# Residual block with S5 and HGRN sequence mixers and gated MLP

A Trainium2 kernel in Tile, and a series of changes to it. Each change is traced through the code, then its result is given.

The kernel splits weights and activations into high and low float32r parts and forms each projection tile from three matmuls per 128-row block of the weights, accumulated in one PSUM bank. For each head, `main_steps` issues the projections, and the generators `hgrn_mix` and `s5_half` are stepped between them by the tables `MIX0`, `MIX1`, `S5A` and `S5B`, with `step(g, 99)` running whatever is left. `hgrn_mix` treats a half sequence as four chunks of 128 tokens: it builds decay-scaled keys in `Kb` and queries in `Qb`, forms scores in `psc`, copies them under the causal mask `cmask` into a zeroed tile of `sTs`, and sums values and carried state into `po`. Its working tiles come from tag `hh` with `NHH` slots, and its PSUM tiles from tag `sm`. Semaphores follow from tracked reads and writes of tiles, and a slot is reused once the last reader of its tile is done; the gated MLP over `NP` pairs of column blocks closes the block.

## The inputs

The reference program's inputs, by name, type and shape:

~~~text
x: float32 [1, 1024, 1024]
meta_tokens: float32 [16, 1024]
mix_norm_g: float32 [1, 1024]
w_in: float32 [1, 1024, 7168]
ssm_lambda_re: float32 [1, 64, 64]
ssm_lambda_im: float32 [1, 64, 64]
ssm_log_dt: float32 [1, 64]
ssm_b_re: float32 [1, 64, 64, 16]
ssm_b_im: float32 [1, 64, 64, 16]
ssm_c_re: float32 [1, 64, 16, 64]
ssm_c_im: float32 [1, 64, 16, 64]
ssm_d: float32 [1, 1024]
ssm_w_glu: float32 [1, 1024, 1024]
w_ssm_proj: float32 [1, 1024, 1024]
hgrn_lb_logits: float32 [2, 1024]
hgrn_norm_g: float32 [1, 128]
w_hgrn_proj: float32 [1, 1024, 1024]
w_out: float32 [1, 1024, 1024]
ffn_norm_g: float32 [1, 1024]
w_up: float32 [1, 1024, 5632]
conv_w: float32 [1, 3, 5632]
conv_b: float32 [1, 5632]
w_down: float32 [1, 2816, 1024]
final_norm_g: float32 [1024]
~~~

## The kernel

This version passes the check below. Parts that the changes do not touch are left out, as marked.

~~~python
import math
from contextlib import ExitStack
import concourse.bass as bass
import concourse.tile as tile
from concourse import mybir
from concourse.masks import make_identity
from concourse._compat import with_exitstack
F32 = mybir.dt.float32
F32R = mybir.dt.float32r
I32 = mybir.dt.int32
U8 = mybir.dt.uint8
BF16 = mybir.dt.bfloat16
AF = mybir.ActivationFunctionType
ALU = mybir.AluOpType
MUL, ADD, SUB, MAX, MIN = ALU.mult, ALU.add, ALU.subtract, ALU.max, ALU.min
DRAM = bass.MemoryType.DRAM
PSUM = bass.MemoryType.PSUM
P = 128
D = 1024
NK = D // P
NM = 16
NT = D + NM
T0 = 14
N1 = NT - T0
FF = 2816
NF = FF // P
EPS = 1e-6
TC = 8
NC = NT // TC
NTL = [(0, 344), (344, 344), (688, 352)]
N1L = [(0, 342), (342, 342), (684, 342)]
HB = 528
NPO = (0, 2, 4, 5)
NJ0 = 2
NHH = 12
KN = 640
NGATE = (3, 1, 1, 1, 1, 1, 1, 1, 6)
NWARM = 9
MAGIC = 12582912.0
# ... lines 40 to 49 left out
):
    nc = tc.nc
    WQ = nc.sync
    V, S, G, PE, SY = nc.vector, nc.scalar, nc.gpsimd, nc.tensor, nc.sync
    def tt(e, o, a, b, op):
        e.tensor_tensor(out=o, in0=a, in1=b, op=op)
    def ts(e, o, a, s1, op0, s2=None, op1=None):
        if op1 is None:
            e.tensor_scalar(out=o, in0=a, scalar1=s1, scalar2=None, op0=op0)
        else:
            e.tensor_scalar(out=o, in0=a, scalar1=s1, scalar2=s2, op0=op0, op1=op1)
    def stt(e, o, a, s, b, op0, op1):
        e.scalar_tensor_tensor(out=o, in0=a, scalar=s, in1=b, op0=op0, op1=op1)
    def act(o, i, f, **kw):
        S.activation(out=o, in_=i, func=f, **kw)
    def scan(o, a, b, init, op0, op1):
        V.tensor_tensor_scan(out=o, data0=a, data1=b, initial=init, op0=op0, op1=op1)
    def bc(ap, ax, shape):
        return ap.unsqueeze(ax).to_broadcast(shape)
    const = ctx.enter_context(tc.tile_pool(name="const", bufs=1))
    wpool = ctx.enter_context(tc.tile_pool(name="wpool", bufs=2))
    psums = [tc.alloc_tile_pool(name="psum1", bufs=1, space=PSUM)]
    dram = ctx.enter_context(tc.tile_pool(name="dram", bufs=1, space=DRAM))
    def cst(shape, name, dt=F32):
        return const.tile(shape, dt, name=name)
    def pj():
        return psums[-1].tile([P, 512], F32, tag="pj", name="pj", bufs=7 if len(psums) == 1 else 3)
    def sm():
        return psums[-1].tile([P, 512], F32, tag="sm", name="sm", bufs=1 if len(psums) == 1 else 5)
    phase1 = ExitStack()
    phase1.enter_context(tc.manual_schedule())
    ident = cst([P, P], "ident")
    make_identity(nc, ident)
    ones1 = cst([P, 1], "ones1")
    G.memset(ones1, 1.0)
    g1s, g2s = cst([P, NK], "g1s"), cst([P, NK], "g2s")
    SY.dma_start(g1s, g1)
    def rsqrt(y, v, t, h):
        ts(V, y.bitcast(I32), v.bitcast(I32), 1, ALU.logical_shift_right)
        ts(V, y.bitcast(I32), y.bitcast(I32), -1.0, MUL, float(0x5F3759DF), ADD)
        ts(V, h, v, -0.5, MUL)
        for _ in range(3):
            tt(V, t, y, y, MUL)
            tt(V, t, t, h, MUL)
            stt(V, y, t, 1.5, y, ADD, MUL)
    def token_rstd(acc, n, dst, pool):
        nt = (n + P - 1) // P
        last = n - (nt - 1) * P
        ps = sm()
        for i in range(nt):
            m = min(P, n - P * i)
            for j, a in enumerate(acc):
                PE.matmul(
                    ps[:m, i : i + 1], a[:, P * i : P * i + m], ones1, start=(j == 0), stop=(j == len(acc) - 1)
                )
        v, y, t, h = (pool.tile([P, 9], F32, name=f"tr{j}_{n}", tag=f"tr{j}") for j in range(4))
# ... lines 106 to 110 left out
        for b in range(0, n, 512):
            w = min(512, n - b)
            ps = sm()
            for i in range(b // P, (b + w + P - 1) // P):
                m = min(P, n - P * i)
                o = P * i - b
                PE.matmul(
                    ps[:, o : o + m], y[:m, i : i + 1].to_broadcast([m, P]), ident[:m, :m], start=True, stop=True
                )
            S.copy(out=dst[:, b : b + w], in_=ps[:, :w])
            yield
    def step(g, n=1):
        for _ in range(n):
            next(g, None)
    def load_raw(src):
        raw = wpool.tile([P, NK, P], F32, tag="wr", name="wr")
        WQ.dma_start(raw, src)
        return raw
    def load_w(src):
        return split_w(load_raw(src))
    def split_w(raw):
        hi = wpool.tile([P, NK, P], F32R, tag="wh", name="wh")
        lo = wpool.tile([P, NK, P], F32R, tag="wl", name="wl")
        S.copy(out=hi, in_=raw)
        tt(V, lo, raw, hi.bitcast(F32), SUB)
        return hi, lo
    def proj_tile(hl, ah, al, off, s, l):
        hi, lo = hl
        ps = pj()
        n = 0
        for k in range(NK):
            for w, x in ((hi, ah), (hi, al), (lo, ah)):
                PE.matmul(
                    ps[:, :l], w[:, k, :], x[:, k, off + s : off + s + l], start=(n == 0), stop=(n == 3 * NK - 1)
                )
                n += 1
        return ps[:, :l]
    def proj_steps(src, ah, al, off, tiles, evac):
        hl = load_w(src)
        for s, l in tiles:
            evac(proj_tile(hl, ah, al, off, s, l), s, l)
            yield
    def proj(*a):
        for _ in proj_steps(*a):
            pass
    slot_a = tc.alloc_tile_pool(name="slot_a", bufs=1, side="right")
    ah = slot_a.tile([P, NK, NT], F32R, name="ah")
    al = slot_a.tile([P, NK, NT], F32R, name="al")
    u_d = [dram.tile([P, TC, NC], F32, name=f"u_d{b}") for b in range(NK)]
    y_d = [dram.tile([P, TC, NC - 1], F32, name=f"y_d{b}") for b in range(NK)]
    yb_d = [dram.tile([P, N1], F32, name=f"yb_d{b}") for b in range(NK)]
    ga_d = [dram.tile([P, N1], F32, name=f"ga_d{b}") for b in range(2 * NK)]
    t_d = [dram.tile([P, 32, NC], F32, name=f"t_d{i}") for i in range(3)]
    ap_d = dram.tile([TC, 2, 64, 64], F32, name="ap_d")
    s5c = tc.alloc_tile_pool(name="s5c", bufs=1)
    XK = s5c.tile([P, 64, 9], F32, name="XK")
    YK = s5c.tile([P, 64, 9], F32, name="YK")
    X2 = s5c.tile([P, 64], F32, name="X2")
    Y2 = s5c.tile([P, 64], F32, name="Y2")
    r8 = s5c.tile([P, 64], F32, name="r8")
    mV = s5c.tile([P, HB], BF16, name="mV")
    mC = s5c.tile([P, HB], BF16, name="mC")
    mE = s5c.tile([P, HB], BF16, name="mE")
    cmask = s5c.tile([P, P], U8, name="cmask")
    lbs = s5c.tile([P, 2, NK], F32, name="lbs")
    c0 = s5c.tile([P, NK], F32, name="c0")
    c1 = s5c.tile([P, NK], F32, name="c1")
    hgh = s5c.tile([P, 1], F32, name="hgh")
    dds = s5c.tile([16, 64], F32, name="dds")
    p1 = tc.alloc_tile_pool(name="p1", bufs=1, side="right")
    p0 = tc.alloc_tile_pool(name="p0", bufs=1)
    accs = [p0.tile([P, NT], F32, name=f"acc{i}") for i in range(2)]
    rstd = p0.tile([P, NT], F32, name="rstd")
    def masks():
        for m, starts in ((mV, [(0, 32)]), (mC, []), (mE, [(31, 32)])):
            G.memset(m, 0.0)
            for a, st in starts:
                G.memset(m[:, 0:512].rearrange("p (a b) -> p a b", b=st)[:, :, a : a + 1], 1.0)
        G.memset(mV[:, 512:513], 1.0)
        G.memset(mV[:, 16:528].rearrange("p (a b) -> p a b", b=128)[:, :, 0:1], 1.0)
        G.memset(mC[:, 0:1], 1.0)
        G.memset(mC[:, 16:528].rearrange("p (a b) -> p a b", b=128)[:, :, 0:1], 1.0)
        G.memset(mE[:, 16:528].rearrange("p (a b) -> p a b", b=128)[:, :, 127:128], 1.0)
        G.memset(mE[:, 15:16], 1.0)
        cmf = p1.tile([P, P], F32, name="cmf")
        G.memset(cmf, 1.0)
        G.affine_select(
            out=cmf, in_=cmf, pattern=[[-1, P]], compare_op=ALU.is_ge, fill=0.0, base=0, channel_multiplier=1
        )
        V.tensor_copy(out=cmask, in_=cmf)
    def small_consts():
        SY.dma_start(lbs, lbl)
        SY.dma_start(hgh, hgn)
        SY.dma_start(dds, dd)
        yield
        ts(V, hgh, hgh, 0.5, MUL)
        df = p1.tile([P, NK], F32, name="lbdf")
        tt(V, df, lbs[:, 0, :], lbs[:, 1, :], SUB)
        act(df, df, AF.Tanh, scale=0.5)
        ts(V, df, df, 0.5, MUL, 0.5, ADD)
        ts(V, c0, df, 0.5, MUL, 0.5, ADD)
        ts(V, c1, df, -0.5, MUL, 0.5, ADD)
    def cmul(e, orr, oi, ar, ai, br, bi, t1, t2):
        tt(e, t1, ar, br, MUL)
        tt(e, t2, ai, bi, MUL)
        tt(e, orr, t1, t2, SUB)
        tt(e, t1, ar, bi, MUL)
        tt(e, t2, ai, br, MUL)
        tt(e, oi, t1, t2, ADD)
    def s5_params():
        W = 160
        def pt(name):
            return p1.tile([P, W], F32, name=name)
        EP = p1.tile([P, 8, 2, 32], F32, name="EP")
# ... lines 225 to 272 left out
        yield
        L2, L1, L3 = slice(0, 64), slice(64, 128), slice(128, 160)
        e = [(cs[:, L3], sn[:, L3])]
        w1, w2 = h2[:, 0:32], h2[:, 32:64]
        for i in range(10):
            c, s = e[-1]
            if i < 2:
                nx = p1.tile([P, 2, 32], F32, name=f"ex{i}")
                oc, os_ = nx[:, 0, :], nx[:, 1, :]
            else:
                oc, os_ = EP[:, i - 2, 0, :], EP[:, i - 2, 1, :]
            tt(V, w1, c, c, MUL)
# ... lines 285 to 299 left out
        pw = p1.tile([P, 2, 9, W], F32, name="pw")
        t1 = p1.tile([P, 4, W], F32, name="pt1")
        t2 = p1.tile([P, 4, W], F32, name="pt2")
# ... lines 303 to 307 left out
        for m in (1, 2, 4):
            br = bc(pw[:, 0, m, :], 1, [P, m, W])
            bi = bc(pw[:, 1, m, :], 1, [P, m, W])
            cmul(
                V, pw[:, 0, m + 1 : 2 * m + 1, :], pw[:, 1, m + 1 : 2 * m + 1, :], pw[:, 0, 1 : m + 1, :],
# ... lines 313 to 331 left out
        LO, HI = slice(0, 64), slice(64, 128)
# ... lines 333 to 345 left out
        apw = p1.tile([64, 2, TC, 64], F32, name="apw")
# ... lines 347 to 353 left out
    def s5_tables(EP, a, e):
        tC = tb.tile([P, 16, NC], F32, name=f"tC{a}")
        tS = tb.tile([P, 16, NC], F32, name=f"tS{a}")
        t1 = tb.tile([P, 16, 32], F32, name=f"t1{a}")
        t2 = tb.tile([P, 16, 32], F32, name=f"t2{a}")
# ... lines 359 to 382 left out
    def by_j(t):
        return t.rearrange("p (c j) -> p c j", j=TC)
    uts = [p1.tile([P, TC, NC], F32, tag="ut", name="ut", bufs=3) for _ in range(2)]
    def part(ut, s, l):
        return ut.rearrange("p j c -> p c j")[:, s // TC : (s + l) // TC, :]
    warm = accs[1][:, 0:256].bitcast(BF16)
# ... lines 389 to 392 left out
    def w3(pool, n):
        return [pool.tile([P, NK, P], d, tag=t, name=t, bufs=n) for t, d in (("wr", F32), ("wh", F32R), ("wl", F32R))]
    def banks():
        return [pj() for _ in NTL]
    w01 = [w3(p0, 1), w3(wpool, 2)]
    pss = [banks(), banks()]
    xrs = [p0.tile([P, NT], F32, name=f"xr{k}") for k in range(NK)]
    def chunk(w3_, pst, k):
        raw, hi, lo = w3_
        for n, (w, x) in enumerate(((hi, ah), (lo, ah), (hi, al))):
            for ps, (s, l) in zip(pst, NTL):
                PE.matmul(
                    ps[:, :l], w[:, k, :], x[:, k, s : s + l], start=(k == 0 and n == 0), stop=(k == NK - 1 and n == 2)
                )
    def b01(i, k):
        chunk(w01[i], pss[i], k)
    def evac_u(ut, pst):
        for ps, (s, l) in zip(pst, NTL):
            S.copy(out=part(ut, s, l), in_=by_j(ps[:, :l]))
    def split_into(w3_):
        raw, hi, lo = w3_
        S.copy(out=hi, in_=raw)
        tt(V, lo, raw, hi.bitcast(F32), SUB)
    def square(k):
        on_pool = k in (0, 2, 4)
        a = accs[0 if on_pool else 1]
        d = a if k < 2 else p0.tile([P, NT], F32, tag="sq", name="sq", bufs=2)
        if on_pool:
            tt(G, d, xrs[k], xrs[k], MUL)
        else:
            act(d, xrs[k], AF.Square)
        if k > 1:
            tt(G if on_pool else V, a, a, d, ADD)
    def x_cols(k):
        return NTL if k < 2 else [(0, NT)]
# ... lines 428 to 468 left out
    def scale_out(i):
        u0 = uts[i].rearrange("p j c -> p c j")
        tt(V, u0, u0, by_j(rstd), MUL)
        SY.dma_start(u_d[i], uts[i])
    def renorm(k):
        S.copy(out=ah[:, k, :], in_=xrs[k])
        tt(V, al[:, k, :], xrs[k], ah[:, k, :].bitcast(F32), SUB)
# ... lines 476 to 489 left out
    for i in (2, 3):
        uts.append(p1.tile([P, TC, NC], F32, tag="ut", name="ut", bufs=3))
# ... lines 492 to 497 left out
    def u_tile(b, ut, s, l):
        S.copy(out=part(ut, s, l), in_=by_j(proj_tile(hl, ah, al, 0, s, l)))
    hpa = tc.alloc_tile_pool(name="hpa", bufs=1, reuse_waits="tile")
    tb = tc.alloc_tile_pool(name="tb", bufs=1, side="right")
    step(consts)
    for b in range(4, NK):
        if b > 4:
            hl = load_w(wi[b])
        ut = p1.tile([P, TC, NC], F32, tag="ut", name="ut", bufs=3)
# ... lines 507 to 513 left out
    def full(h, name):
        return hps[h % 2].tile([P, NT + 1], F32, tag="hf", name=name, bufs=4)
    def half(name):
        return hps[1].tile([P, HB], F32, tag="hh", name=name, bufs=NHH)
    def ev_copy(dst):
        def f(ps, s, l):
            S.copy(out=dst[:, s : s + l], in_=ps)
        return f
    def ev_tanh(dst):
        def f(ps, s, l):
            act(dst[:, s : s + l], ps, AF.Tanh, scale=0.5)
        return f
    def hgrn_proj_in(h, st):
        vT, f, q, gt = (full(h, n) for n in ("vT", "f", "q", "gt"))
        st.extend((q, f, vT, gt))
        def ev_silu(ps, s, l):
            th = hpa.tile([P, 342], F32, tag="hs", name="th", bufs=3)
            act(th, ps, AF.Tanh, scale=0.5)
            S.copy(out=gt[:, s : s + l], in_=ps)
            stt(V, gt[:, s : s + l], th, 1.0, gt[:, s : s + l], ADD, MUL)
        yield from proj_steps(wi[24 + h], ah, al, 0, NTL, ev_copy(vT))
        yield from proj_steps(wi[16 + h], ah, al, 0, NTL, ev_tanh(f))
        G.memset(f[:, NT : NT + 1], 0.0)
        act(f[:, 0:NT], f[:, 0:NT], AF.Identity, scale=c1[:, h : h + 1], bias=c0[:, h : h + 1])
        yield from proj_steps(wi[8 + h], ah, al, T0, N1L, ev_copy(q))
        yield from proj_steps(wi[32 + h], ah, al, T0, N1L, ev_silu)
    def chunks(ap):
        return ap.rearrange("p (n b) -> p n b", n=4)
    def o_norm(po, n, m, gt, cols, carry_o0=None):
        ss = hps[1].tile([P, 4], F32, tag="n0", name="ss", bufs=2)
# ... lines 544 to 546 left out
        y, t, hh = (hps[1].tile([P, 4], F32, tag=f"n{j}", name=f"n{j}", bufs=2) for j in (1, 2, 3))
        ts(V, ss[:m, :n], ss[:m, :n], 1.0 / P, MUL, EPS, ADD)
        rsqrt(y[:m, :n], ss[:m, :n], t[:m, :n], hh[:m, :n])
        on = half("on")
        tt(
            V, on[:m, : n * P].rearrange("p (n b) -> p n b", n=n), po[:m, : n * P].rearrange("p (n b) -> p n b", n=n),
            bc(y[:m, :n], 2, [m, n, P]), MUL,
        )
        def fin():
            pb = sm()
            for i in range(n):
                PE.transpose(pb[:, i * m : (i + 1) * m], on[:m, i * P : (i + 1) * P], ident[:m, :m])
            g = gt[:, cols : cols + n * m]
            stt(V, g, pb[:, : n * m], hgh, g, MUL, MUL)
        return fin
    def hgrn_mix(h, hh, carry, q, f, vT, gt):
        if True:
            x0 = 512 * hh
            fx = f[:, x0 : x0 + HB]
            k, Vp, Wp, Cp = half("k"), half("V"), half("W"), half("C")
# ... lines 567 to 570 left out
            vtok = half("vtok")
            pv = sm()
            for n in range(4):
                PE.transpose(pv[:, n * P : (n + 1) * P], vT[:, x0 + 16 + n * P : x0 + 16 + (n + 1) * P], ident)
            S.copy(out=vtok[:, 0:512], in_=pv)
            yield
            q4 = q[:, x0 + 2 : x0 + 514].rearrange("p (a b) -> p a b", b=32)
            V4 = Vp[:, 16:528].rearrange("p (a b) -> p a b", b=32)
            W4 = Wp[:, 16:528].rearrange("p (a b) -> p a b", b=32)
            Rt, Qb, ko = half("R"), half("Qb"), half("ko")
            R4 = Rt[:, 0:512].rearrange("p (a b) -> p a b", b=32)
            Q4 = Qb[:, 0:512].rearrange("p (a b) -> p a b", b=32)
            V.reciprocal(out=R4[:, :, 0:16], in_=W4[:, :, 0:16])
            V.reciprocal(out=R4[:, :, 16:32], in_=V4[:, :, 16:32])
            K6 = Kb[:, 0 : 4 * KN].rearrange("p (n i w) -> p n i w", n=4, w=160)
            def by32(ap):
                return ap.rearrange("p (n i w) -> p n i w", n=4, w=32)
            tt(V, K6[:, :, :, 0:32], by32(k[:, 0:512]), by32(Wp[:, 0:512]), MUL)
            K4 = Kb[:, 16 : 16 + 4 * KN].rearrange("p (n e) -> p n e", n=4)
            V3 = chunks(Vp[:, 16:528])
            for i in (1, 2, 3):
                w = 32 * i - 16
# ... lines 593 to 595 left out
                )
            ko3 = chunks(ko[:, 0:512])
            tt(
                V, ko3[:, :, 0:112], K4[:, :, 384 : 384 + 112], V3[:, :, 127:128].to_broadcast([P, 4, 112]), MUL,
            )
            tt(V, ko3[:, :, 112:128], chunks(k[:, 16:528])[:, :, 112:128], chunks(Wp[:, 16:528])[:, :, 112:128], MUL)
            yield
            tt(V, K6[:, :, :, 32:48], by32(k[:, 16:528])[:, :, :, 16:32], by32(Rt[:, 0:512])[:, :, :, 16:32], MUL)
            tt(V, Q4[:, :, 0:16], q4[:, :, 0:16], R4[:, :, 0:16], MUL)
            tt(V, Q4[:, :, 16:32], q4[:, :, 16:32], V4[:, :, 16:32], MUL)
            pk = sm()
            nn = 4 if hh == 0 else 3
            for n in range(nn):
                PE.transpose(pk[:, n * P : (n + 1) * P], ko[:, n * P : (n + 1) * P], ident)
            kot = half("kot")
            S.copy(out=kot[:, : nn * P], in_=pk[:, : nn * P])
            if hh == 0:
                m0 = hps[1].tile([P, 4], F32, tag="m0", name="m0", bufs=1)
                V.reciprocal(out=m0[:, 0:2], in_=Wp[:, 14:16])
                tt(V, m0[:, 2:4], m0[:, 0:2], q[:, 0:2], MUL)
                p0 = sm()
                PE.transpose(p0[:16, 0:P], vT[:, 0:16], ident)
                PE.transpose(p0[:16, P : 2 * P], Kb[:, 0:16], ident)
                PE.matmul(p0[:16, 2 * P : 2 * P + 2], Kb[:, 0:16], m0[:, 2:4], start=True, stop=True)
                vk0 = hps[1].tile([16, 2 * P], F32, tag="vk0", name="vk0", bufs=1)
                S.copy(out=vk0, in_=p0[:16, 0 : 2 * P])
                s0 = hps[1].tile([16, 2], F32, tag="s0", name="s0", bufs=1)
                tt(V, s0, p0[:16, 2 * P : 2 * P + 2], m16, MUL)
                po0 = sm()
                PE.matmul(po0[:, P : 2 * P], vk0[:, P : 2 * P], vk0[:, 0:P], start=True, stop=True)
                PE.matmul(po0[:2, 0:P], s0, vk0[:, 0:P], start=True, stop=True)
            yield
            pp = sm()
            for n in range(nn):
                PE.matmul(
                    pp[:, n * P : (n + 1) * P], kot[:, n * P : (n + 1) * P], vtok[:, n * P : (n + 1) * P], start=True,
                    stop=True,
                )
            St = half("St")
            if hh == 0:
                S.copy(out=St[:, 0:P], in_=po0[:, P : 2 * P])
                o_norm(po0, 1, 2, gt, 0)()
            else:
                V.tensor_copy(out=St[:, 0:P], in_=carry)
            for n in range(nn):
                dst = carry if n == 3 else St[:, (n + 1) * P : (n + 2) * P]
                x = 16 + n * P + 127
                stt(V, dst, St[:, n * P : (n + 1) * P], Cp[:, x : x + 1], pp[:, n * P : (n + 1) * P], MUL, ADD)
            tt(V, Cp[:, 16:528], Cp[:, 16:528], q[:, x0 + 2 : x0 + 514], MUL)
            psc = sm()
            for n in range(4):
                for i in range(4):
                    e = 16 + KN * n + 128 * i
                    q0 = n * P + 32 * i
                    PE.matmul(
                        psc[32 * i : 32 * i + 32, n * P : (n + 1) * P], Qb[:, q0 : q0 + 32], Kb[:, e : e + P],
                        start=True, stop=True,
                    )
            sS = sTs[hh]
            V.copy_predicated(out=sS, mask=bc(cmask, 1, [P, 4, P]), data=chunks(psc))
            yield
            pT = sm()
            for n in range(4):
                PE.transpose(pT[:, n * P : (n + 1) * P], sS[:, n, :], ident)
            sT = Rt[:, 0:512].rearrange("p (n b) -> p n b", n=4)
            S.copy(out=sT, in_=chunks(pT))
            yield
            po = sm()
            for n in range(4):
                c = slice(n * P, (n + 1) * P)
                PE.matmul(po[:, c], sT[:, n, :], vtok[:, c], start=True, stop=False)
                PE.matmul(po[:, c], Cp[:, 16 + n * P : 16 + (n + 1) * P], St[:, c], start=False, stop=True)
            fin = o_norm(po, 4, P, gt, 2 + x0)
            yield
            fin()
        if hh == 1:
            SY.dma_start(yb_d[h], gt[:, 0:N1])
    def s5_half(hb):
# ... lines 674 to 676 left out
        Ct = sp.tile([P, 4, NC], F32, tag="ct", name="Ct")
        St = sp.tile([P, 4, NC], F32, tag="st", name="St")
        rows = slice(64 * gs, 64 * gs + 64)
        for dst, i, r in ((Ct, 0, 0), (Ct, 0, 64), (St, 1, 0), (St, 2, 64)):
            SY.dma_start(dst[r : r + 64], t_d[i][rows, 4 * b : 4 * b + 4, :])
        U = sp.tile([P, 4, NC], F32, tag="run", name="U", bufs=4)
        for g in range(4):
            SY.dma_start(U[:, g, :], u_d[b][c0_ + 16 * g : c0_ + 16 * g + 16].rearrange("h j c -> j h c"))
        Av = sp.tile([P, 2, 256], F32, tag="pt", name="Av", bufs=3)
        Bv = sp.tile([P, 2, 256], F32, tag="pt", name="Bv", bufs=3)
# ... lines 687 to 694 left out
        W = sp.tile([P, 4, 2, 64], F32, tag="w", name="W")
        t1 = sp.tile([P, 4, 64], F32, tag="ptmp", name="t1", bufs=2)
        t2 = sp.tile([P, 4, 64], F32, tag="ptmp", name="t2", bufs=2)
        A = [Av[:, ri, :].rearrange("p (g x) -> p g x", g=4) for ri in range(2)]
        B = [Bv[:, ri, :].rearrange("p (g x) -> p g x", g=4) for ri in range(2)]
        cmul(V, W[:, :, 0, :], W[:, :, 1, :], A[0], A[1], B[0], B[1], t1, t2)
        bl = sp.tile([P, 2, 4, 16], F32, tag="bl", name="bl")
        cl = sp.tile([P, 2, 4, 16], F32, tag="cl", name="cl")
        SY.dma_start(bl, bp[:, :, g0 : g0 + 4, :])
        SY.dma_start(cl, cp[:, :, g0 : g0 + 4, :])
        Vk = sp.tile([P, 4, 9, 16], F32, tag="vk", name="Vk")
        vt = sp.tile([P, 4, 9, 16], F32, tag="pt", name="vt", bufs=3)
        gg = slice(g0, g0 + 4)
        sh = [P, 4, 9, 16]
        tt(V, Vk, cl[:, 0].unsqueeze(2).to_broadcast(sh), XK[:, gg, :].unsqueeze(3).to_broadcast(sh), MUL)
# ... lines 710 to 715 left out
        yield
        pk = sm()
        for g in range(4):
            PE.matmul(
                pk[:16, g * P : (g + 1) * P], bl[:, 0, g, :], Vk[:, g, 0:8, :].rearrange("p k h -> p (k h)"), start=True,
                stop=True,
            )
        kt = sp.tile([16, 4, P], F32, tag="pt", name="kt", bufs=3)
        S.copy(out=kt, in_=pk[:16, :].rearrange("p (g x) -> p g x", g=4))
        di = sp.tile([16, 4, 16], F32, tag="di", name="di")
        tt(V, di, bc(ident[:16, :16], 1, [16, 4, 16]), dds[:, g0 : g0 + 4].unsqueeze(2).to_broadcast([16, 4, 16]), MUL)
        tt(V, kt[:, :, 0:16], kt[:, :, 0:16], di, ADD)
        KT = KTs[0]
# ... lines 729 to 731 left out
        w = sp.tile([P, 4, NC], F32, tag="run", name="w", bufs=4)
        for a in range(2):
            pw_ = sm()
            for g in (2 * a, 2 * a + 1):
                PE.matmul(
                    pw_[:, (g - 2 * a) * NC : (g - 2 * a + 1) * NC], W[:, g].rearrange("p r x -> p (r x)"), U[:, g, :],
                    start=True, stop=True,
                )
            S.copy(out=w[:, 2 * a : 2 * a + 2, :], in_=pw_[:, : 2 * NC].rearrange("p (g c) -> p g c", g=2))
        x = sp.tile([P, 4, NC], F32, tag="run", name="x", bufs=4)
        def swap(o, i):
            SY.dma_start(o[0:64], i[64:128])
            SY.dma_start(o[64:128], i[0:64])
        ws = sp.tile([P, 4, NC], F32, tag="run", name="ws", bufs=4)
# ... lines 746 to 758 left out
        yo = sp.tile([P, 4, NC - 1], F32, tag="yo", name="yo")
        for a in range(2):
            py = sm()
            for g in (2 * a, 2 * a + 1):
                o = py[:, (g - 2 * a) * (NC - 1) : (g - 2 * a + 1) * (NC - 1)]
                PE.matmul(o, KT[:, g, :], U[:, g, 1:NC], start=True, stop=False)
                PE.matmul(
                    o, Vk[:, g, 1:9, :].rearrange("p k h -> p (k h)"), w[:, g, 0 : NC - 1], start=False, stop=True
                )
            act(
# ... lines 769 to 774 left out
    G.memset(m16, 1.0)
    G.affine_select(
        out=m16, in_=m16, pattern=[[1, 2]], compare_op=ALU.is_ge, fill=0.0, base=T0, channel_multiplier=-1
    )
    def ga_steps(m):
        def ev(ps, s, l):
            g = hpa.tile([P, 342], F32, tag="hs", name="ga", bufs=3)
            act(g, ps, AF.Tanh, scale=0.5)
            SY.dma_start(ga_d[m][:, s : s + l], g)
        yield from proj_steps(wi[40 + m], ah, al, T0, N1L, ev)
    gates = iter(range(2 * NK))
    def gate_steps(n):
        for _ in range(n):
            yield from ga_steps(next(gates))
    def main_steps(h, st):
        if h < NK:
            yield from hgrn_proj_in(h, st)
        yield from gate_steps(NGATE[h])
    MIX0 = {0: 1, 1: 1, 2: 1, 3: 1, 4: 1, 5: 1, 6: 1}
    MIX1 = {4: 1, 5: 1, 7: 1, 8: 1, 9: 1, 10: 1, 11: 1}
    S5A = {0: 1, 2: 1, 3: 1, 4: 1, 5: 1, 6: 1}
    S5B = {8: 1, 9: 1, 10: 1, 11: 1, 12: 1, 13: 1}
    prev = []
    for _ in main_steps(0, prev):
        step(params)
        step(tabs[1])
    step(params, 99)
    step(tabs[1], 99)
    tb.release()
    p1.release()
    psums.pop().release()
    psums.append(None)
    psums.append(tc.alloc_tile_pool(name="psum2", bufs=1, space=PSUM, reuse_waits="tile"))
    sp = tc.alloc_tile_pool(name="sp", bufs=1, reuse_waits="tile")
    hp = tc.alloc_tile_pool(name="hp", bufs=1, reuse_waits="tile")
    hps.append(hp)
    Kb = hp.tile([P, 16 + 4 * KN], F32, name="Kb")
    sTs = [hp.tile([P, 4, P], F32, name=f"sT{i}") for i in range(2)]
    KTs = [sp.tile([P, 4, P], F32, name=f"KT{i}") for i in range(1)]
    for t in [Kb] + sTs + KTs:
        G.memset(t, 0.0)
    for h in range(1, NK + 1):
        st = []
        carry = hp.tile([P, P], F32, tag="carry", name="carry", bufs=2)
        fill = [
            (hgrn_mix(h - 1, 0, carry, *prev), MIX0), (hgrn_mix(h - 1, 1, carry, *prev), MIX1),
            (s5_half(2 * h - 2), S5A), (s5_half(2 * h - 1), S5B),
        ]
        for u, _ in enumerate(main_steps(h, st)):
            for g, when in fill:
                step(g, when.get(u, 0))
        for g, _ in fill:
            step(g, 99)
        prev = st
# ... lines 829 to 832 left out
    t3 = tc.alloc_tile_pool(name="t3", reuse_waits="tile", bufs=4, side="right")
    slot_b = tc.alloc_tile_pool(name="slot_b", reuse_waits="tile", bufs=1)
    bh = slot_b.tile([P, NK, N1], F32R, name="bh")
    bl_ = slot_b.tile([P, NK, N1], F32R, name="bl_")
    slot_c = tc.alloc_tile_pool(name="slot_c", reuse_waits="tile", bufs=1)
    mc = slot_c.tile([P, NK, N1], F32, name="mc")
    def tmp(name):
        return t3.tile([P, TC * (NC - 1)], F32, tag="t3", name=name)
    for m in range(NK):
        SY.dma_start(mc[:, m, :], ga_d[NK + m])
        yr = tmp("yr")
        SY.dma_start(yr[:, 0:N1], yb_d[m])
        S.copy(out=bh[:, m, :], in_=yr[:, 0:N1])
        tt(V, bl_[:, m, :], yr[:, 0:N1], bh[:, m, :].bitcast(F32), SUB)
    def ynat(t):
        v = t.rearrange("p (t c) -> p c t", t=TC)
        return [(slice(0, 2), v[:, 0, 6:8]), (slice(2, N1), v[:, 1 : NC - 1, :])]
    def nat(ap, sl):
        a = ap[:, sl]
        return a if sl.start == 0 else a.rearrange("p (c t) -> p c t", t=TC)
    for m in range(NK):
        def ev_hp(ps, s, l, m=m):
            stt(V, mc[:, m, s : s + l], mc[:, m, s : s + l], 1.0, ps, ADD, MUL)
# ... lines 856 to 858 left out
        for sl, v in ynat(yr):
            S.copy(out=nat(ah[:, m, 0:N1], sl), in_=v)
            tt(V, nat(al[:, m, 0:N1], sl), v, nat(ah[:, m, 0:N1], sl).bitcast(F32), SUB)
    for m in range(NK):
# ... lines 863 to 865 left out
        def ev_glu(ps, s, l, th=th):
            act(th[:, s : s + l], ps, AF.Tanh, scale=0.5)
        proj(wglu[m], ah, al, 0, N1L, ev_glu)
        for sl, v in ynat(yr):
            stt(V, nat(th, slice(sl.start, sl.stop)), nat(th, sl), 1.0, v, ADD, MUL)
        act(bh[:, m, :], th[:, 0:N1], AF.Copy, scale=0.5)
        stt(V, bl_[:, m, :], th[:, 0:N1], 0.5, bh[:, m, :].bitcast(F32), MUL, SUB)
# ... lines 873 to 875 left out
        def ev_sp(ps, s, l, ga=ga):
            stt(V, ga[:, s : s + l], ga[:, s : s + l], 1.0, ps, ADD, MUL)
# ... lines 878 to 882 left out
    slot_h = tc.alloc_tile_pool(name="slot_h", reuse_waits="tile", bufs=1)
    ht = slot_h.tile([P, NK, D], F32, name="ht")
    rs2 = slot_h.tile([P, N1], F32, name="rs2")
    SY.dma_start(g2s, g2)
    acc = rs2
    for m in range(NK):
        xr = tmp("xr")
        SY.dma_start(xr[:, 0:N1], xt[m * P : (m + 1) * P, T0:NT])
        def ev_o(ps, s, l, xr=xr):
            tt(V, xr[:, s : s + l], xr[:, s : s + l], ps, ADD)
# ... lines 893 to 895 left out
        if m == 0:
            act(acc, xr[:, 0:N1], AF.Square)
        else:
            sq = tmp("sq")
            act(sq[:, 0:N1], xr[:, 0:N1], AF.Square)
            tt(V if m > 5 else G, acc, acc, sq[:, 0:N1], ADD)
        for a in range(2):
            pt_ = sm()
            for i in range(4):
                c = 2 + (4 * a + i) * P
                PE.transpose(pt_[:, i * P : (i + 1) * P], xr[:, c : c + P], ident)
            S.copy(
                out=ht[:, 4 * a : 4 * a + 4, m * P : (m + 1) * P], in_=pt_.rearrange("p (n b) -> p n b", n=4)
            )
# ... lines 910 to 912 left out
    fp = tc.alloc_tile_pool(name="fp", reuse_waits="tile", bufs=1, side="right")
    cws = fp.tile([P, 3, 2 * NF], F32, name="cws")
    cbs = fp.tile([P, 2 * NF], F32, name="cbs")
    epst = fp.tile([P, 1], F32, name="epst")
    G.memset(epst, EPS)
    gfb = fp.tile([P, D], F32, name="gfb")
# ... lines 919 to 921 left out
    def up(j, cuts=(slice(0, D),)):
        pre = fp.tile([P, N1], F32, tag="pre", name="pre", bufs=2)
        def ev_up(ps, s, l):
            tt(V, pre[:, s : s + l], ps, rs2[:, s : s + l], MUL)
        proj(wup[j], bh, bl_, 0, N1L, ev_up if j else ev_copy(pre))
        if j == 0:
            tt(V, pre, pre, rs2, MUL)
        u = fp.tile([P, D], F32, tag="u", name="u", bufs=4)
# ... lines 930 to 935 left out
    NP = NF // 2
    HALVES = (slice(0, D // 2), slice(D // 2, D))
    def final(i):
        ss, y, t, v = (fp.tile([P, 1], F32, tag=f"f{q}", name=f"f{q}", bufs=4) for q in range(4))
        jk = fp.tile([P, N1], F32, tag="pre", name="jk", bufs=2)
        o = fp.tile([P, D], F32, tag="u", name="o", bufs=4)
# ... lines 942 to 953 left out
        if i in NPO:
            act(o, o, AF.Copy, scale=y)
            SY.dma_start(rows, o)
            return
        for c in (slice(0, D),) if i < NK - 1 else HALVES:
            stt(V, o[:, c], ht[:, i, c], y, gfb[:, c], MUL, MUL)
            SY.dma_start(rows[:, c], o[:, c])
    for part in range(NP):
        acts, wds = [], []
        for j in (2 * part, 2 * part + 1):
            u1 = up(j)
            th = fp.tile([P, D], F32, tag="u", name="th", bufs=4)
            act(th, u1, AF.Tanh, scale=0.5)
            stt(V, u1, th, 1.0, u1, ADD, MUL)
            cuts = HALVES if j == NF - 1 else (slice(0, D),)
            u2 = up(NF + j, cuts)
            xh = fp.tile([P, D], F32R, tag="xh", name="xh", bufs=3)
            xl = fp.tile([P, D], F32R, tag="xl", name="xl", bufs=3)
            for c in cuts:
                tt(G if part < NP - 1 else V, u2[:, c], u1[:, c], u2[:, c], MUL)
                act(xh[:, c], u2[:, c], AF.Copy, scale=0.5)
                stt(V, xl[:, c], u2[:, c], 0.5, xh[:, c].bitcast(F32), MUL, SUB)
            acts.append((xh, xl))
            wr = fp.tile([P, D], F32, tag="dr", name="dr", bufs=2)
            WQ.dma_start(wr, wdn[j])
            wh = fp.tile([P, D], F32R, tag="dh", name="dh", bufs=2)
            wl = fp.tile([P, D], F32R, tag="dl", name="dl", bufs=2)
            S.copy(out=wh, in_=wr)
            tt(V, wl, wr, wh.bitcast(F32), SUB)
            wds.append((wh, wl))
        def down(i, hf, ps, js):
            c = slice(512 * hf, 512 * hf + 512)
            for j in js:
                (xh, xl), (wh, wl) = acts[j], wds[j]
                for n, (a, w) in enumerate(((xh, wh), (xh, wl), (xl, wh))):
                    PE.matmul(
                        ps, a[:, i * P : (i + 1) * P], w[:, c], start=(j == 0 and n == 0), stop=(j == 1 and n == 2)
                    )
        def fold(i, hf, ps):
            c = slice(512 * hf, 512 * hf + 512)
            tt(V, ht[:, i, c], ht[:, i, c], ps, ADD)
        if part < NP - 1:
            for i in range(NK):
                for hf in range(2):
                    ps = sm()
                    down(i, hf, ps, (0, 1))
                    fold(i, hf, ps)
        else:
            with tc.manual_schedule():
                fins = []
                for i0, n in ((0, NJ0),) + tuple((i, 1) for i in range(NJ0, NK)):
                    grp = [(i, hf, pj() if hf else sm()) for i in range(i0, i0 + n) for hf in range(2)]
                    for g in grp:
                        down(*g, (0,))
# ... lines 1008 to 1023 left out
    def wt(w):
        k, n = w.shape
        return np.ascontiguousarray(w.reshape(k // 128, 128, n // 128, 128).transpose(2, 1, 0, 3))
    def col(v):
        return np.ascontiguousarray(v.reshape(-1, 128).T)
# ... lines 1029 to 1045 left out
    def stack(l):
        l2 = np.concatenate([l.T, l.T], axis=0)
        l1 = np.concatenate([l, l], axis=0)
        l3 = l.reshape(8, 2, 4, 64).transpose(1, 3, 0, 2).reshape(128, 32)
        return np.ascontiguousarray(np.concatenate([l2, l1, l3], axis=1))
# ... lines 1051 to 1054 left out
    def dup(r, m):
        s = np.stack([r, m], axis=1)
        return np.ascontiguousarray(np.concatenate([s, s], axis=0))
# ... lines 1058 to 1061 left out
def kernel(**inputs):
# ... lines 1063 to 1069 left out
    for name, a in _layout(inputs).items():
        arrays[f"in_{name}_dram"] = a
        args.append(nc.dram_tensor(f"in_{name}_dram", a.shape, _mybir.dt.from_np(a.dtype), kind="ExternalInput").ap())
    args.append(nc.dram_tensor("out_0_dram", (D, D), F32, kind="ExternalOutput").ap())
    with _tile.TileContext(nc, schedule_with_timeline_sim=True) as tc:
        block_kernel(tc, *args)
    r = _run(nc, [arrays], core_ids=[0])
    return r.results[0]["out_0_dram"].reshape(1, D, D)
~~~

## The check

Each version is built for the chip and then run in the instruction-level simulator with its race detector on. The run must end, and the outputs must be finite and agree with the reference within bounds. A version can fail by a data race (a PSUM bank conflict among them), a semaphore race, a deadlock, NaN or inf, wrong values, a read of memory that it has not written, or a refusal by the build. The simulator fills memory that was never written with NaN and refuses most reads of bytes that still belong to an earlier tile. Tile gives a tile its slot at its first write; tiles of one tag take their slots in the order in which the code first writes them, while other ready work may be reordered; a deadlock over slots is found when the kernel is built.

## Change 1, to the kernel above

~~~diff
--- before.py
+++ after.py
@@ -194,9 +194,12 @@
         G.memset(mE[:, 15:16], 1.0)
         cmf = p1.tile([P, P], F32, name="cmf")
         G.memset(cmf, 1.0)
-        G.affine_select(
-            out=cmf, in_=cmf, pattern=[[-1, P]], compare_op=ALU.is_ge, fill=0.0, base=0, channel_multiplier=1
-        )
+        for r in range(4):
+            R = slice(32 * r, 32 * r + 32)
+            G.affine_select(
+                out=cmf[R, 0:32], in_=cmf[R, 0:32], pattern=[[1, 32]], compare_op=ALU.is_ge, fill=0.0, base=0,
+                channel_multiplier=-1,
+            )
         V.tensor_copy(out=cmask, in_=cmf)
     def small_consts():
         SY.dma_start(lbs, lbl)
~~~

The change rebuilds `cmf`, and so `cmask`, with four `affine_select` calls on `cmf[R, 0:32]` that keep columns at or above the row within each 32-partition group, leaving the other columns at one. Two things are to be checked: whether `cmask` still marks exactly keys at or before the query in the layout of `psc`, and whether each `affine_select` counts partitions from the start of `R`.

`PE.matmul` takes `Qb[:, q0 : q0 + 32]` as stationary operand and `Kb[:, e : e + P]` as moving operand, so a partition of `psc` is a query and a column is a key; the mask must be one where column <= row. The new `pattern=[[1, 32]]` with `channel_multiplier=-1` keeps column `c` where `c - p >= 0`, and columns 32 to 127 keep the one of `G.memset(cmf, 1.0)`. In band 0, row 1 has zero at column 0 and one at column 2: query 1 loses key 0 and takes key 2, which comes later. In bands 1 to 3 the diagonal block lies in columns of ones.

The row `p` runs from 0 to 31 in every call: in the Trainium skill, "SBUF — State Buffer", an operand is a start address and the instruction carries only a count of active channels. All four bands thus hold the same triangle.

`V.copy_predicated(out=sS, ...)` leaves the memset zero at past keys among columns 0 to 31 and copies scores of later ones, and `pT`, `sT` and `po` carry both into the output of every chunk.

Verdict: it gives wrong values.

Result: the version gave wrong values.

~~~text
output 0 (1, 1024, 1024): relative error 1.374e+00 (under 2e-2 is asked for); farthest at (0, 797, 244): 43.00841522216797 for -19.365819931030273
~~~

## Change 2, to the kernel above

~~~diff
--- before.py
+++ after.py
@@ -646,19 +646,19 @@
             for n in range(4):
                 for i in range(4):
                     e = 16 + KN * n + 128 * i
-                    q0 = n * P + 32 * i
+                    m = 32 * (i + 1)
                     PE.matmul(
-                        psc[32 * i : 32 * i + 32, n * P : (n + 1) * P], Qb[:, q0 : q0 + 32], Kb[:, e : e + P],
-                        start=True, stop=True,
+                        psc[:m, n * P + 32 * i : n * P + 32 * i + 32], Kb[:, e : e + m],
+                        Qb[:, n * P + 32 * i : n * P + 32 * i + 32], start=True, stop=True,
                     )
-            sS = sTs[hh]
-            V.copy_predicated(out=sS, mask=bc(cmask, 1, [P, 4, P]), data=chunks(psc))
-            yield
-            pT = sm()
-            for n in range(4):
-                PE.transpose(pT[:, n * P : (n + 1) * P], sS[:, n, :], ident)
-            sT = Rt[:, 0:512].rearrange("p (n b) -> p n b", n=4)
-            S.copy(out=sT, in_=chunks(pT))
+            sT = sTs[hh]
+            for r in range(4):
+                R = slice(32 * r, 32 * r + 32)
+                w = P - 32 * r
+                V.copy_predicated(
+                    out=sT[R, :, 32 * r : P], mask=bc(cmask[R, 0:w], 1, [32, 4, w]),
+                    data=psc[R, :].rearrange("p (n b) -> p n b", n=4)[:, :, 32 * r : P],
+                )
             yield
             po = sm()
             for n in range(4):
@@ -811,7 +811,7 @@
     Kb = hp.tile([P, 16 + 4 * KN], F32, name="Kb")
     sTs = [hp.tile([P, 4, P], F32, name=f"sT{i}") for i in range(2)]
     KTs = [sp.tile([P, 4, P], F32, name=f"KT{i}") for i in range(1)]
-    for t in [Kb] + sTs + KTs:
+    for t in sTs + KTs:
         G.memset(t, 0.0)
     for h in range(1, NK + 1):
         st = []
~~~

The change computes `psc` with keys on partitions, copies it under `cmask` straight into `sTs[hh]` without the transpose stage and its yield, and drops the memset of `Kb`. Two things are to be checked: whether `cmask[R, 0:w]` admits exactly keys at or before the query in every band `R`, and whether every column of `Kb[:, e : e + m]` is written before its matmul.

`PE.matmul` now has `Kb[:, e : e + m]` first and `Qb` second, and it computes `lhsT.T @ rhs` (the Trainium skill, "TensorE: Matmul & The Clock Gate"), so partitions of `psc` are keys and columns are queries. In band `r`, local row `p` is key `32r + p` and column `c` of the slice is query `32r + c`; the mask must be one where `c >= p`. The untouched `affine_select`, with `[[-1, P]]` and `channel_multiplier=1`, is one where `c <= 32r + p`. In band 0 key 5 goes to queries 0 to 5 and is refused to query 6 onward. In band 1 columns 0 to 31 are all ones, so query 32 takes keys 33 to 63.

Within each 640-column chunk the window runs from `16 + 128i` to `160i + 47`. `K6` writes the 48 columns from `160i`, and from `i` = 1 the stretch before them is `32 * i - 16` long, the loop's `w`; the kernel's own mask admits these same columns.

`Kb` is sound, then. `sT` holds acausal scores, and `po` sums the wrong keys.

Verdict: it gives wrong values.

Result: the version gave wrong values.

~~~text
output 0 (1, 1024, 1024): relative error 1.374e+00 (under 2e-2 is asked for); farthest at (0, 797, 244): 43.0084114074707 for -19.36579704284668
~~~

## Change 3, to the kernel above

~~~diff
--- before.py
+++ after.py
@@ -194,9 +194,12 @@
         G.memset(mE[:, 15:16], 1.0)
         cmf = p1.tile([P, P], F32, name="cmf")
         G.memset(cmf, 1.0)
-        G.affine_select(
-            out=cmf, in_=cmf, pattern=[[-1, P]], compare_op=ALU.is_ge, fill=0.0, base=0, channel_multiplier=1
-        )
+        for r in range(4):
+            R = slice(32 * r, 32 * r + 32)
+            G.affine_select(
+                out=cmf[R, 0:32], in_=cmf[R, 0:32], pattern=[[1, 32]], compare_op=ALU.is_ge, fill=0.0, base=0,
+                channel_multiplier=-1,
+            )
         V.tensor_copy(out=cmask, in_=cmf)
     def small_consts():
         SY.dma_start(lbs, lbl)
@@ -790,8 +793,8 @@
         if h < NK:
             yield from hgrn_proj_in(h, st)
         yield from gate_steps(NGATE[h])
-    MIX0 = {0: 1, 1: 1, 2: 1, 3: 1, 4: 1, 5: 1, 6: 1}
-    MIX1 = {4: 1, 5: 1, 7: 1, 8: 1, 9: 1, 10: 1, 11: 1}
+    MIX0 = {0: 1, 1: 1, 2: 1, 3: 1, 5: 1, 6: 1}
+    MIX1 = {4: 1, 5: 1, 7: 1, 8: 1, 10: 1, 11: 1}
     S5A = {0: 1, 2: 1, 3: 1, 4: 1, 5: 1, 6: 1}
     S5B = {8: 1, 9: 1, 10: 1, 11: 1, 12: 1, 13: 1}
     prev = []
@@ -811,7 +814,7 @@
     Kb = hp.tile([P, 16 + 4 * KN], F32, name="Kb")
     sTs = [hp.tile([P, 4, P], F32, name=f"sT{i}") for i in range(2)]
     KTs = [sp.tile([P, 4, P], F32, name=f"KT{i}") for i in range(1)]
-    for t in [Kb] + sTs + KTs:
+    for t in sTs + KTs:
         G.memset(t, 0.0)
     for h in range(1, NK + 1):
         st = []
~~~

The change rebuilds `cmask` from four 32-row triangles, removes one step each from `MIX0` and `MIX1`, and drops the memset of `Kb`, while the score matmuls stay as they were. Two things are to be checked: whether `cmask` is the causal mask for `psc` with queries on partitions, and whether every column of `Kb[:, e : e + P]` is written before the matmul reads it.

The score matmuls keep `Qb` first, so `psc` has queries on partitions and keys on columns. `cmf` now keeps `c >= p` in columns 0 to 31 of each 32-row band and ones in columns 32 to 127: row 0 admits key 5, and row 5 refuses key 0. That is not a causal mask, but only `V.copy_predicated` uses it, after all sixteen matmuls into `psc`.

The windows `Kb[:, e : e + P]` with `e = 16 + KN * n + 128 * i` cover columns 16 to 527 of each 640-column chunk, 512 in all. `K6` receives 48 columns in each of four 160-column blocks, 192; the loop closes one call per `i`, with `w` of 16, 48 and 80, 144 more. At most 336 of the 512 are written: block 0 of `K6` ends at column 47, while its window runs to 143.

The memset now covers only `sTs + KTs`, and `hp` is opened after `tb.release()` and `p1.release()`. At the first head the PE reads columns of `Kb` that still belong to earlier tiles, before the wrong mask is reached.

Verdict: it reads memory that it has not written, or goes out of bounds.

Result: the version read memory that it had not written, or went out of bounds.

~~~text
RuntimeError: Attempt to read data for sbuf tensor Kb_2047 (id: 147) accessed memory that's potentially conflicting with
  - tC0_1167 (line 358, id: 98)
~~~

## Change 4, to the kernel above

~~~diff
--- before.py
+++ after.py
@@ -790,8 +790,8 @@
         if h < NK:
             yield from hgrn_proj_in(h, st)
         yield from gate_steps(NGATE[h])
-    MIX0 = {0: 1, 1: 1, 2: 1, 3: 1, 4: 1, 5: 1, 6: 1}
-    MIX1 = {4: 1, 5: 1, 7: 1, 8: 1, 9: 1, 10: 1, 11: 1}
+    MIX0 = {0: 1, 1: 1, 2: 1, 3: 1, 5: 1, 6: 1}
+    MIX1 = {4: 1, 5: 1, 7: 1, 8: 1, 10: 1, 11: 1}
     S5A = {0: 1, 2: 1, 3: 1, 4: 1, 5: 1, 6: 1}
     S5B = {8: 1, 9: 1, 10: 1, 11: 1, 12: 1, 13: 1}
     prev = []
~~~

The change removes step 4 from `MIX0` and step 9 from `MIX1`, so later stages of `hgrn_mix` are issued later relative to the projections and each other. Two things are to be checked: whether the live `half` tiles of both generators fit the `NHH` slots of tag `hh` without a circular wait, and whether the first half reads `Kb` before the second half overwrites it.

In the printed stages `k`, `Vp`, `Wp` and `ko` are last read by stage three, `Qb` and `kot` by stage four, `Cp`, `vtok`, `Rt` and `St` by the `po` matmuls of stage six, and `on` by `fin`. After steps 0 to 3 the first half keeps four tiles: `Cp`, `vtok`, `Rt`, `St`. At step 4 the second half adds five, making 9. At step 5 the first half's `sT` reuses `Rt`, and the second half first writes `Rt` and `ko`: 11, one below `NHH`. At step 6 `po` reads the four old tiles before `on` is written, so 7 + 1 are held; `Qb` and `kot` at step 7 make 10. No first write needs a slot whose last reader is issued after it. The leftover `fin` calls run in `step(g, 99)`, each holding one `on`.

The first half last reads `Kb` in the `psc` matmuls of step 3. The second half first writes `K6` at step 5, so the tracked write-after-read dependency holds it behind those matmuls. `carry` is likewise written at step 3 and read at step 8.

Verdict: it passes the check.

Result: the version passed the check.

## Change 5, on top of change 4

~~~diff
--- before.py
+++ after.py
@@ -194,9 +194,12 @@
         G.memset(mE[:, 15:16], 1.0)
         cmf = p1.tile([P, P], F32, name="cmf")
         G.memset(cmf, 1.0)
-        G.affine_select(
-            out=cmf, in_=cmf, pattern=[[-1, P]], compare_op=ALU.is_ge, fill=0.0, base=0, channel_multiplier=1
-        )
+        for r in range(4):
+            R = slice(32 * r, 32 * r + 32)
+            G.affine_select(
+                out=cmf[R, 0:32], in_=cmf[R, 0:32], pattern=[[1, 32]], compare_op=ALU.is_ge, fill=0.0, base=0,
+                channel_multiplier=-1,
+            )
         V.tensor_copy(out=cmask, in_=cmf)
     def small_consts():
         SY.dma_start(lbs, lbl)
@@ -646,19 +649,19 @@
             for n in range(4):
                 for i in range(4):
                     e = 16 + KN * n + 128 * i
-                    q0 = n * P + 32 * i
+                    m = 32 * (i + 1)
                     PE.matmul(
-                        psc[32 * i : 32 * i + 32, n * P : (n + 1) * P], Qb[:, q0 : q0 + 32], Kb[:, e : e + P],
-                        start=True, stop=True,
+                        psc[:m, n * P + 32 * i : n * P + 32 * i + 32], Kb[:, e : e + m],
+                        Qb[:, n * P + 32 * i : n * P + 32 * i + 32], start=True, stop=True,
                     )
-            sS = sTs[hh]
-            V.copy_predicated(out=sS, mask=bc(cmask, 1, [P, 4, P]), data=chunks(psc))
-            yield
-            pT = sm()
-            for n in range(4):
-                PE.transpose(pT[:, n * P : (n + 1) * P], sS[:, n, :], ident)
-            sT = Rt[:, 0:512].rearrange("p (n b) -> p n b", n=4)
-            S.copy(out=sT, in_=chunks(pT))
+            sT = sTs[hh]
+            for r in range(4):
+                R = slice(32 * r, 32 * r + 32)
+                w = P - 32 * r
+                V.copy_predicated(
+                    out=sT[R, :, 32 * r : P], mask=bc(cmask[R, 0:w], 1, [32, 4, w]),
+                    data=psc[R, :].rearrange("p (n b) -> p n b", n=4)[:, :, 32 * r : P],
+                )
             yield
             po = sm()
             for n in range(4):
@@ -811,7 +814,7 @@
     Kb = hp.tile([P, 16 + 4 * KN], F32, name="Kb")
     sTs = [hp.tile([P, 4, P], F32, name=f"sT{i}") for i in range(2)]
     KTs = [sp.tile([P, 4, P], F32, name=f"KT{i}") for i in range(1)]
-    for t in [Kb] + sTs + KTs:
+    for t in sTs + KTs:
         G.memset(t, 0.0)
     for h in range(1, NK + 1):
         st = []
~~~

The change computes `psc` with keys on partitions, copies it into `sTs[hh]` under a rebuilt `cmask` without the transpose stage and its yield, and drops the memset of `Kb`. Two things are to be checked: whether `cmask[R, 0:w]` admits exactly keys at or before the query in every band `R`, and whether `Kb[:, e : e + m]` and the `psc` region copied are fully written first.

Each `affine_select` covers 32 channels, so `p` runs from 0 to 31 in every band and `cmask` is one where `c >= p`, with ones from column 32. `V.copy_predicated` maps row `p` to key `32r + p` and column `c` to query `32r + c`. For `c` below 32 that is key <= query exactly; for `c` from 32 every query is later than the band's keys. Columns before `32r` are never copied and keep the zero from `G.memset` over `sTs`.

The window `Kb[:, e : e + m]` is columns `16 + 128i` to `160i + 47` of a chunk: `K6` writes the last 48, or all 32 for `i` = 0, and from `i` = 1 the `32 * i - 16` before them are the loop's `w`. The read for `ko`, columns 400 to 511, lies inside block 3's window.

Block `i` writes partitions 0 to `32i + 31` of `psc`; band `r` reads only blocks `i >= r`, which reach its rows. `start=True` clears written-bits and not data (the Trainium skill, "PSUM — Partial Sum Buffer"), and nothing accumulates, so the sixteen blocks stand together in one bank.

Verdict: it passes the check.

Result: the version passed the check.

## Change 6, on top of change 5

~~~diff
--- before.py
+++ after.py
@@ -194,12 +194,9 @@
         G.memset(mE[:, 15:16], 1.0)
         cmf = p1.tile([P, P], F32, name="cmf")
         G.memset(cmf, 1.0)
-        for r in range(4):
-            R = slice(32 * r, 32 * r + 32)
-            G.affine_select(
-                out=cmf[R, 0:32], in_=cmf[R, 0:32], pattern=[[1, 32]], compare_op=ALU.is_ge, fill=0.0, base=0,
-                channel_multiplier=-1,
-            )
+        G.affine_select(
+            out=cmf, in_=cmf, pattern=[[-1, P]], compare_op=ALU.is_ge, fill=0.0, base=0, channel_multiplier=1
+        )
         V.tensor_copy(out=cmask, in_=cmf)
     def small_consts():
         SY.dma_start(lbs, lbl)
@@ -793,8 +790,8 @@
         if h < NK:
             yield from hgrn_proj_in(h, st)
         yield from gate_steps(NGATE[h])
-    MIX0 = {0: 1, 1: 1, 2: 1, 3: 1, 5: 1, 6: 1}
-    MIX1 = {4: 1, 5: 1, 7: 1, 8: 1, 10: 1, 11: 1}
+    MIX0 = {0: 1, 1: 1, 2: 1, 3: 1, 4: 1, 5: 1, 6: 1}
+    MIX1 = {4: 1, 5: 1, 7: 1, 8: 1, 9: 1, 10: 1, 11: 1}
     S5A = {0: 1, 2: 1, 3: 1, 4: 1, 5: 1, 6: 1}
     S5B = {8: 1, 9: 1, 10: 1, 11: 1, 12: 1, 13: 1}
     prev = []
@@ -814,7 +811,7 @@
     Kb = hp.tile([P, 16 + 4 * KN], F32, name="Kb")
     sTs = [hp.tile([P, 4, P], F32, name=f"sT{i}") for i in range(2)]
     KTs = [sp.tile([P, 4, P], F32, name=f"KT{i}") for i in range(1)]
-    for t in sTs + KTs:
+    for t in [Kb] + sTs + KTs:
         G.memset(t, 0.0)
     for h in range(1, NK + 1):
         st = []
~~~

The change restores the single full-width `affine_select` for `cmf`, the seven-step `MIX0` and `MIX1`, and the memset of `Kb`, while keeping the key-on-partition scores. Two things are to be checked: whether `cmask[R, 0:w]` admits exactly keys at or before the query in every band `R`, and whether the restored steps keep the `half` tiles within the `NHH` slots without a circular wait.

The single `affine_select` runs over all 128 rows with `[[-1, P]]` and `channel_multiplier=1`, so `cmask` is one where column <= row. The scores still have keys on partitions: in band `r`, row `32r + p` is that key and column `c` of the slice is query `32r + c`, which calls for `c >= p`. The mask gives `c <= 32r + p`. In band 0 key 3 is copied for queries 0 to 3 and refused to queries 4 to 127. In band 3, `w` is 32 and `c <= 96 + p` always holds, so query 96 takes keys 97 to 127.

`hgrn_mix` here has six stages, and `next(g, None)` absorbs the seventh step. At step 4 the first half's `po` frees `Cp`, `vtok` and `St` and leaves `on`, and the second half adds five `half` tiles. At step 5 `fin` frees `on`, and `Rt` and `ko` make 7; `Qb` and `kot` at step 7 make 9 of the 12 slots, so nothing waits in a circle.

The program ends, but `sT` holds future scores and lacks past ones, and `po` sums them for every chunk.

Verdict: it gives wrong values.

Result: the version gave wrong values.

~~~text
output 0 (1, 1024, 1024): relative error 1.374e+00 (under 2e-2 is asked for); farthest at (0, 797, 244): 43.0084114074707 for -19.365819931030273
~~~

## Change 7, to the kernel above

~~~diff
--- before.py
+++ after.py
@@ -647,9 +647,9 @@
                 for i in range(4):
                     e = 16 + KN * n + 128 * i
                     q0 = n * P + 32 * i
+                    m = 32 * (i + 1)
                     PE.matmul(
-                        psc[32 * i : 32 * i + 32, n * P : (n + 1) * P], Qb[:, q0 : q0 + 32], Kb[:, e : e + P],
-                        start=True, stop=True,
+                        psc[32 * i : m, n * P : n * P + m], Qb[:, q0 : q0 + 32], Kb[:, e : e + m], start=True, stop=True
                     )
             sS = sTs[hh]
             V.copy_predicated(out=sS, mask=bc(cmask, 1, [P, 4, P]), data=chunks(psc))
@@ -811,7 +811,7 @@
     Kb = hp.tile([P, 16 + 4 * KN], F32, name="Kb")
     sTs = [hp.tile([P, 4, P], F32, name=f"sT{i}") for i in range(2)]
     KTs = [sp.tile([P, 4, P], F32, name=f"KT{i}") for i in range(1)]
-    for t in [Kb] + sTs + KTs:
+    for t in sTs + KTs:
         G.memset(t, 0.0)
     for h in range(1, NK + 1):
         st = []
~~~

The change narrows each score matmul to the first `m` keys, so block `i` writes only `psc[32 * i : m, n * P : n * P + m]`, and drops the memset of `Kb`. Two things are to be checked: whether every element of `psc` that `V.copy_predicated` reads has been written in that tile, and whether every column of `Kb[:, e : e + m]` is written before its matmul.

Block `i` writes rows `32 * i` to `m - 1` and columns `n * P` to `n * P + m - 1`, with `m` of 32, 64, 96 and 128. In each chunk, rows 0 to 31 thus lack columns 32 to 127, rows 32 to 63 lack 64 to 127, and rows 64 to 95 lack 96 to 127. `V.copy_predicated(out=sS, mask=bc(cmask, 1, [P, 4, P]), data=chunks(psc))` takes all 128 partitions and 512 columns of `psc` as data. `psc` is a new `sm()` tile; `psum1` had filled all eight banks with seven `pj` and one `sm`, so the slots of `psum2` lie on used banks, and a word that `psc` has not written still belongs to an earlier tile or was never written.

The windows `Kb[:, e : e + m]` end at column `160i + 47`, where `K6` ends, and from `i` = 1 start `32 * i - 16` columns before `K6`, the loop's `w`; for `i` = 0 the window lies inside `K6`. The matmuls therefore run on written keys.

The copy behind them is refused at the first half of the first head. The mask would not have selected these words: `cmask` is zero at each missing word, since its column exceeds its row.

Verdict: it reads memory that it has not written, or goes out of bounds.

Result: the version read memory that it had not written, or went out of bounds.

~~~text
RuntimeError: Attempt to read data for psum tensor sm_2314 (id: 62) accessed memory that's potentially conflicting with
  - pj_498 (line 76, id: 17)
  - pj_1447 (line 76, id: 31)
  - pj_1858 (line 76, id: 45)
~~~

## Change 8, on top of change 5

~~~diff
--- before.py
+++ after.py
@@ -793,8 +793,8 @@
         if h < NK:
             yield from hgrn_proj_in(h, st)
         yield from gate_steps(NGATE[h])
-    MIX0 = {0: 1, 1: 1, 2: 1, 3: 1, 5: 1, 6: 1}
-    MIX1 = {4: 1, 5: 1, 7: 1, 8: 1, 10: 1, 11: 1}
+    MIX0 = {0: 1, 1: 1, 2: 1, 3: 1, 4: 1, 5: 1, 6: 1}
+    MIX1 = {4: 1, 5: 1, 7: 1, 8: 1, 9: 1, 10: 1, 11: 1}
     S5A = {0: 1, 2: 1, 3: 1, 4: 1, 5: 1, 6: 1}
     S5B = {8: 1, 9: 1, 10: 1, 11: 1, 12: 1, 13: 1}
     prev = []
~~~

The change puts step 4 back into `MIX0` and step 9 back into `MIX1`, so the later stages of the shortened `hgrn_mix` are issued earlier. Two things are to be checked: whether the `half` and `sm()` tiles live under the new interleaving get slots without a circular wait, and whether `step` leaves an exhausted generator harmless, with `yb_d[h]` stored after both calls of `fin`.

`hgrn_mix` in the version it starts from has five yields, so six stages, and `Rt` is last read in stage three. After step 3 the first half holds `Cp`, `vtok` and `St`. At step 4 its `po` matmuls free them and `on` takes a slot, then the second half adds five: 6. At step 5 `fin` frees `on`, and `Rt` and `ko` make 7; `Qb` and `kot` at step 7 make 9 of `NHH` = 12. With `len(psums)` at 2, `sm` has five slots. `pv`, `pk`, `p0`, `pp`, `psc`, `po` and `pb` are each read out in the stage that writes them; only `po0` crosses a yield, from step 2 to step 3, where it stands beside `pp` and `pb`, three in all.

Step 6 of `MIX0` and step 11 of `MIX1` meet finished generators, and `next(g, None)` returns without issuing anything. `gt` gets columns 0 to 1 at step 3, 2 to 513 from `fin` at step 5 and 514 to 1025 from `fin` at step 10. `SY.dma_start(yb_d[h], gt[:, 0:N1])` follows in that last stage, and the tracked reads order it after all three.

Verdict: it passes the check.

Result: the version passed the check.
